# A change to a kernel

A Trainium2 kernel in raw Bass. Each change is traced through the code before it is run; then its result is given, and at the end why.

## The inputs

From the reference program:

~~~python
D_MODEL = 1024
BATCH = 1
SEQ = 512
DEPTH = 2
MIX_WIDTH = D_MODEL
SSM_WIDTH = MIX_WIDTH // 2
POOL_WIDTH = MIX_WIDTH - SSM_WIDTH
SSM_GROUP = 16
SSM_GROUPS = SSM_WIDTH // SSM_GROUP
SSM_STATE = 64
POOL_WINDOWS = (2, 4, 8, 16)
POOL_GROUPS = 4
POOL_GROUP_WIDTH = POOL_WIDTH // POOL_GROUPS
PEER_HEADS = 8
PEER_N_KEYS = 128
PEER_N_EXPERTS = PEER_N_KEYS * PEER_N_KEYS
PEER_KEY_DIM = 256
PEER_HALF = PEER_KEY_DIM // 2
PEER_TOPK = 16
PEER_CHUNK = 128
RMS_EPS = 1e-6
DT_MIN = 1e-3
DT_MAX = 1e-1
kernel_name = 'hybrid_s5_pool_peer'
_drawn_inputs = setup_inputs
def setup_inputs(seed: int = 0) -> dict:
    key = jax.random.key(seed)
    ks = jax.random.split(key, 26)
    f32 = jnp.float32
    def nrm(k, shape, scale):
        return jax.random.normal(k, shape, f32) * scale
    def gain(k, shape):
        return 1.0 + 0.05 * jax.random.normal(k, shape, f32)
    nl, g, p, hh = DEPTH, SSM_GROUPS, SSM_STATE, SSM_GROUP
    x = jax.random.normal(ks[0], (BATCH, SEQ, D_MODEL), f32)
    norm_mix = gain(ks[1], (nl, D_MODEL))
    w_in = nrm(ks[2], (nl, D_MODEL, MIX_WIDTH), D_MODEL ** -0.5)
    a_re = -0.5 + 0.01 * jax.random.normal(ks[3], (nl, g, p), f32)
    a_im = math.pi * jnp.arange(p, dtype=f32) + 0.01 * jax.random.normal(ks[4], (nl, g, p), f32)
    log_dt = jax.random.uniform(ks[5], (nl, g), f32, math.log(DT_MIN), math.log(DT_MAX))
    b_re = nrm(ks[6], (nl, g, p, hh), (2 * hh) ** -0.5)
    b_im = nrm(ks[7], (nl, g, p, hh), (2 * hh) ** -0.5)
    c_re = nrm(ks[8], (nl, g, hh, p), (2 * p) ** -0.5)
    c_im = nrm(ks[9], (nl, g, hh, p), (2 * p) ** -0.5)
    d_skip = nrm(ks[10], (nl, g, hh), 1.0)
    w_glu = nrm(ks[11], (nl, SSM_WIDTH, SSM_WIDTH), SSM_WIDTH ** -0.5)
    b_glu = nrm(ks[12], (nl, SSM_WIDTH), 0.02)
    w_pool = nrm(ks[13], (nl, POOL_GROUPS, POOL_GROUP_WIDTH, POOL_GROUP_WIDTH), POOL_GROUP_WIDTH ** -0.5)
    pool_scale = gain(ks[14], (nl, POOL_WIDTH))
    g_out_ssm = gain(ks[15], (nl, SSM_WIDTH))
    g_out_pool = gain(ks[16], (nl, POOL_WIDTH))
    w_out = nrm(ks[17], (nl, MIX_WIDTH, D_MODEL), MIX_WIDTH ** -0.5)
    norm_ffn = gain(ks[18], (nl, D_MODEL))
    w_q = nrm(ks[19], (nl, D_MODEL, PEER_HEADS * PEER_KEY_DIM), D_MODEL ** -0.5)
    k1 = nrm(ks[20], (nl, PEER_N_KEYS, PEER_HALF), PEER_HALF ** -0.5)
    k2 = nrm(ks[21], (nl, PEER_N_KEYS, PEER_HALF), PEER_HALF ** -0.5)
    u_experts = nrm(ks[22], (nl, PEER_N_EXPERTS, D_MODEL), D_MODEL ** -0.5)
    v_experts = nrm(ks[23], (nl, PEER_N_EXPERTS, D_MODEL), PEER_HEADS ** -0.5)
    norm_final = gain(ks[24], (D_MODEL,))
    return {'x': x, 'norm_mix': norm_mix, 'w_in': w_in, 'a_re': a_re, 'a_im': a_im,
            'log_dt': log_dt, 'b_re': b_re, 'b_im': b_im, 'c_re': c_re, 'c_im': c_im,
            'd_skip': d_skip, 'w_glu': w_glu, 'b_glu': b_glu, 'w_pool': w_pool,
            'pool_scale': pool_scale, 'g_out_ssm': g_out_ssm, 'g_out_pool': g_out_pool,
            'w_out': w_out, 'norm_ffn': norm_ffn, 'w_q': w_q, 'k1': k1, 'k2': k2,
            'u_experts': u_experts, 'v_experts': v_experts, 'norm_final': norm_final}
def setup_inputs(seed=0):
    import zlib
    import numpy as np
    out = dict(_drawn_inputs(seed))
    spreads = {}
    factors = {'a_re': 8.0, 'b_glu': 3.921}
    for name, (base, spread) in spreads.items():
        noise = np.random.default_rng([zlib.crc32(name.encode()), seed]).standard_normal(out[name].shape)
        drawn = base * np.exp(spread * noise) if base else spread * noise
        out[name] = __import__('jax').numpy.asarray(drawn.astype(out[name].dtype))
    for name, factor in factors.items():
        out[name] = (out[name] * factor).astype(out[name].dtype)
    return out
~~~

## The kernel

This version passes the check below. Parts that the changes do not touch are left out, as marked.

~~~python
import math
from contextlib import ExitStack
import concourse.bass as bass
from concourse import mybir
F32 = mybir.dt.float32
I32 = mybir.dt.int32
U32 = mybir.dt.uint32
ALU = mybir.AluOpType
ACT = mybir.ActivationFunctionType
AX_X = mybir.AxisListType.X
P = 128
D = 1024
SEQ = 512
DEPTH = 2
TILES = SEQ // P
STEPS = DEPTH * TILES
KD = D // P
SSM = D // 2
CT = SSM // P
# ... lines 20 to 26 left out
HEADS = 8
KEYS = 128
TOPK = 16
CHOICES = HEADS * TOPK
EXPERTS = KEYS * KEYS
EPS = 1e-6
PAIRS = HEADS // 2
PAIR = 2 * TOPK
SLOTS = 6
WIN_SLOTS = 3
# ... lines 37 to 40 left out
TWO_PI_1 = 6.28125
# ... lines 42 to 48 stand in the diff
B_GLU = D_SKIP + CT
P_SCALE = B_GLU + CT
G_SSM = P_SCALE + CT
# ... lines 52 to 58 stand in the diff
    short = 0
    while (CHOICES - short * (SLOTS - 2)) % SLOTS:
        short += 1
    full = (CHOICES - short * (SLOTS - 2)) // SLOTS
    rounds = [SLOTS] * (full - full // 4) + [SLOTS - 2] * short + [SLOTS] * (full // 4)
    slot_of = [j for n in rounds for j in range(n)]
    last = {j: j - SLOTS for j in range(SLOTS)}
    taken, by_pe, by_dve, turn, turns = -SLOTS, [], [], [], [0] * SLOTS
    for k, j in enumerate(slot_of):
        freed = range(taken, max(taken, last[j] + 1))
        by_dve.append(sum(c in DVE_SUMS for c in freed))
        by_pe.append(len(freed) - by_dve[-1])
        taken = freed.stop
        last[j] = k
# ... lines 73 to 76 left out
def build(nc, x, win, wout, wglu, wpool, wq, keys, params, bc, gffn, gfinal, uv, x_state, out):
    ctx = ExitStack()
    with ctx:
        def sb(name, shape, dt=F32):
            return ctx.enter_context(nc.sbuf_tensor(name, shape, dt))
        def sem(name):
            return ctx.enter_context(nc.semaphore(name))
# ... lines 84 to 87 left out
        keys_sb = sb("keys_sb", [P, 2, KEYS])
# ... lines 89 to 97 left out
        x_pend = sb("x_pend", [P, D])
        x_front = sb("x_front", [P, D])
        h_next = sb("h_next", [P, D])
        hT = sb("hT", [P, KD, P])
        uT = sb("uT", [P, CT, P])
        poolT = sb("poolT", [P, CT, HALO + P])
        work = sb("work", [P, 3 * D])
        tab_c = sb("tab_c", [P, BLOCKS, HALF])
        tab_s = sb("tab_s", [P, BLOCKS, HALF])
        bT = [sb("bT_re", [P, CT, P]), sb("bT_im", [P, CT, P])]
# ... lines 108 to 111 left out
        stat = sb("stat", [P, 24])
# ... lines 113 to 115 left out
        i12 = sb("i12", [P, HEADS, 2, TOPK], U32)
# ... lines 117 to 119 left out
        mhalf = sb("mhalf", [P, TILES - 1])
# ... lines 121 to 123 left out
        bank = ctx.enter_context(nc.psum_tensor("bank", [P, 4, 512], F32))
        ff = ctx.enter_context(nc.psum_tensor("ff", [P, 2, 512], F32))
        win_sb = [work[:, i * D:(i + 1) * D].rearrange("p (k n) -> p k n", k=KD) for i in range(WIN_SLOTS)]
        def piece(a, *shape):
            n = math.prod(shape)
            v = work[:, a:a + n]
            if len(shape) == 2:
                return v.rearrange("p (a b) -> p a b", a=shape[0])
# ... lines 132 to 137 stand in the diff
        weights_in = sem("weights_in")
        wout_in = sem("wout_in")
        wq_in = sem("wq_in")
        x_in = sem("x_in")
        win_in = [sem(f"win_in{i}") for i in range(WIN_SLOTS)]
# ... lines 143 to 145 left out
        dve_own = sem("dve_own")
        act_own = sem("act_own")
# ... lines 148 to 163 left out
        out_sp = sem("out_sp")
# ... lines 165 to 170 stand in the diff
        win_used_sp = sem("win_used_sp")
        projA_act = sem("projA_act")
# ... lines 173 to 198 left out
        qT_pe = sem("qT_pe")
        score_dve = sem("score_dve")
        score_free_pe = sem("score_free_pe")
        e_act = sem("e_act")
# ... lines 203 to 209 stand in the diff
        bdT_dve = sem("bdT_dve")
# ... lines 211 to 213 left out
        def _(sp):
            def load_win(m, layer):
                sp.dma_start(win_sb[m % WIN_SLOTS], win[layer, m]).then_inc(win_in[m % WIN_SLOTS], 16)
            def loads(f, layer, first, begin=False):
                if not begin:
# ... lines 219 to 224 stand in the diff
                src = x_state if layer else x
                row = (f - layer * TILES) * P
                sp.dma_start(x_front[:, :], src[bass.ds(row, P), :]).then_inc(x_in, 16)
                if not begin:
                    sp.wait_ge(front_done_sp, 1)
                    sp.sem_inc(front_done_sp, -1)
# ... lines 231 to 238 stand in the diff
                    sp.dma_start(keys_sb[:, :, :], keys[layer]).then_inc(weights_in, 16)
                    sp.dma_start(gffn_sb[:, :], gffn[layer]).then_inc(weights_in, 16)
                for m in range(WIN_SLOTS, KD):
                    sp.wait_ge(win_used_sp, 1)
                    sp.sem_inc(win_used_sp, -1)
                    load_win(m, layer)
                if first:
                    sp.dma_start(wout_sb[:, :, :], wout[layer]).then_inc(wout_in, 16)
                    sp.dma_start(wq_sb[:, :, :], wq[layer]).then_inc(wq_in, 16)
            def store(s, layer):
                sp.wait_ge(out_sp, 1)
                sp.sem_inc(out_sp, -1)
# ... lines 251 to 258 stand in the diff
                with sp.Fori(s0, s0 + TILES - 1) as s:
# ... lines 260 to 266 left out
            sp.wait_ge(xfront_free_sp, 1)
            sp.sem_inc(xfront_free_sp, -1)
# ... lines 269 to 279 left out
            sp.dma_start(out[(TILES - 1) * P:TILES * P, :], x_pend[:, :]).then_inc(out_stored, 16)
            sp.wait_ge(out_stored, 16 * TILES)
        @block.gpsimd
        def _(pool):
            def power(a, n):
                pool.wait_ge(ms_pool, 1)
# ... lines 286 to 291 stand in the diff
                        pool.wait_ge(idx_pool, 1)
                        pool.sem_inc(idx_pool, -1)
                    if FREED[k]:
                        pool.wait_ge(slot_free_pool, FREED[k])
                        pool.sem_inc(slot_free_pool, -FREED[k])
                    if FREED_DVE[k]:
                        pool.wait_ge(slot_free_by_dve_pool, FREED_DVE[k])
                        pool.sem_inc(slot_free_by_dve_pool, -FREED_DVE[k])
                    nc.gpsimd.indirect_dma_start(
                        out=slots[SLOT_OF[k]][:, :], out_offset=None, in_=uv[:, :],
                        in_offset=bass.IndirectOffsetOnAxis(ap=rows_of[:, k:k + 1], axis=0),
# ... lines 303 to 315 stand in the diff
                    choices(64, CHOICES)
# ... lines 317 to 322 left out
            nc.gpsimd.memset(mhalf[:, :], -0.5)
# ... lines 324 to 327 left out
            pool.sem_inc(consts_pe, 1)
# ... lines 329 to 335 stand in the diff
                s0 = layer * TILES
# ... lines 337 to 341 left out
            power(18, 1)
        @block.scalar
        def _(act):
            def choices(a, b):
                for k in range(a, b):
# ... lines 347 to 352 left out
                    nc.scalar.activation(gelu_sb[:, d:d + 1], dots[:, d:d + 1], ACT.Gelu).then_inc(act_own, 1)
# ... lines 354 to 357 left out
                    act.sem_inc(act_own, -1)
# ... lines 359 to 363 left out
                    nc.scalar.activation(diag[:, DIAG_OF[k], :], ident[:, :], ACT.Copy, scale=dots[:, d:d + 1]).then_inc(diag_pe, 1)
            def setup(layer):
                act.wait_ge(par_in, 16 * (layer + 1))
                nc.scalar.activation(small[:, 0, :], par[:, LOG_DT:LOG_DT + BLOCKS], ACT.Exp).then_inc(set_dve, 1)
                act.wait_ge(set_act, 1)
                act.sem_inc(set_act, -1)
                nc.scalar.activation(small[:, 3, :], small[:, 1, :], ACT.Exp).then_inc(act_own, 1)
                act.wait_ge(act_own, 1)
                act.sem_inc(act_own, -1)
                nc.scalar.activation(small[:, 4, :], small[:, 2, :], ACT.Sin, scale=0.5)
                nc.scalar.activation(small[:, 5, :], small[:, 2, :], ACT.Sin).then_inc(set_dve, 1)
# ... lines 375 to 380 stand in the diff
                nc.scalar.activation(uT[:, :, :], bank[:, 2, :].rearrange("p (a b) -> p a b", a=CT), ACT.Copy).then_inc(act_own, 1)
                act.wait_ge(act_own, 1)
                act.sem_inc(act_own, -1)
                act.sem_inc(uT_pe, 1)
                act.sem_inc(uT_dve, 1)
            def pool_input():
                act.wait_ge(projB_act, 1)
                act.sem_inc(projB_act, -1)
                act.wait_ge(halo_act, 1)
                act.sem_inc(halo_act, -1)
                nc.scalar.activation(poolT[:, :, HALO:], bank[:, 3, :].rearrange("p (a b) -> p a b", a=CT), ACT.Copy).then_inc(act_own, 1)
                act.wait_ge(act_own, 1)
                act.sem_inc(act_own, -1)
                act.sem_inc(poolT_dve, 1)
                act.sem_inc(poolT_pe, 1)
            def gelu_y():
                act.wait_ge(y_act, 1)
                act.sem_inc(y_act, -1)
                nc.scalar.activation(uT[:, :, :], uT[:, :, :], ACT.Gelu).then_inc(y1_pe, 1)
            def glu_gate():
                act.wait_ge(glu_act, 1)
                act.sem_inc(glu_act, -1)
                for n in range(CT):
                    last = nc.scalar.activation(piece(n * P, P), ff[:, 1, n * P:(n + 1) * P], ACT.Sigmoid,
                                                bias=par[:, B_GLU + n:B_GLU + n + 1])
                last.then_inc(sg_dve, 1)
            def square_mixed():
                act.wait_ge(xmid_act, 1)
                act.sem_inc(xmid_act, -1)
                nc.scalar.activation(h_next[:, :], x_front[:, :], ACT.Square, accum_out=stat[:, 10:11]).then_inc(sq_dve, 1)
            def h_turned():
                act.wait_ge(hT2_act, 1)
                act.sem_inc(hT2_act, -1)
                nc.scalar.activation(hT[:, :, :].rearrange("p a b -> p (a b)"),
                                     bank[:, 0:2, :].rearrange("p a b -> p (a b)"), ACT.Copy).then_inc(hT2_pe, 1)
# ... lines 416 to 480 stand in the diff
            glu_gate()
            square_mixed()
            h_turned()
# ... lines 484 to 489 stand in the diff
                    step(s + 1, layer, False, True)
# ... lines 491 to 494 left out
        def _(pe):
            def choices(a, b):
                for k in range(a, b):
                    if k == 0:
                        pe.wait_ge(acc_free_pe, 1)
                        pe.sem_inc(acc_free_pe, -1)
                    if k in DVE_SUMS:
                        continue
                    pe.wait_ge(diag_pe, 1)
                    pe.sem_inc(diag_pe, -1)
                    nc.tensor.matmul(acc[:, 0:512], diag[:, DIAG_OF[k], :], slots[SLOT_OF[k]][:, D:D + 512],
                                     start=k == 0, stop=k == CHOICES - 1, skip_group_check=True).then_inc(diag_free_act, 1)
                    nc.tensor.matmul(acc[:, 512:1024], diag[:, DIAG_OF[k], :], slots[SLOT_OF[k]][:, D + 512:2 * D],
                                     start=k == 0, stop=k == CHOICES - 1, skip_group_check=True).then_inc(slot_free_pool, 1)
                if b == CHOICES:
                    pe.drain().then_inc(acc_dve, 1)
            def turn_maps():
                pe.wait_ge(bd_pe, 1)
                pe.sem_inc(bd_pe, -1)
                for ri in range(2):
                    for q in range(CT):
                        last = nc.tensor.transpose(bank[:, ri, q * P:(q + 1) * P],
                                                   h_next[:, ri * 512 + q * P:ri * 512 + (q + 1) * P], ident[:, :])
                last.then_inc(bdT_dve, 1)
            def turn_x():
                pe.wait_ge(xn_pe, 1)
                pe.sem_inc(xn_pe, -1)
                for k in range(KD):
                    last = nc.tensor.transpose(bank[:, k // 4, (k % 4) * P:(k % 4 + 1) * P],
                                               h_next[:, k * P:(k + 1) * P], ident[:, :])
                last.then_inc(hTp_dve, 1)
            def project(f, m):
# ... lines 527 to 529 left out
                turns = (KD - m % WIN_SLOTS + WIN_SLOTS - 1) // WIN_SLOTS
                pe.wait_ge(win_in[m % WIN_SLOTS], (f * turns + m // WIN_SLOTS + 1) * 16)
# ... lines 532 to 541 stand in the diff
                if q == 0:
# ... lines 543 to 549 left out
                for i in range(4):
                    for ri in range(2):
                        last = nc.tensor.matmul(bank[:, i, ri * P:(ri + 1) * P], bT[ri][32 * i:32 * i + 32, q, :],
                                                uT[32 * i:32 * i + 32, q, :], start=True, stop=True)
                last.then_inc(bu_dve, 1)
            def state_outputs(q):
# ... lines 556 to 558 left out
                for i in range(4):
                    for ri in range(2):
                        last = nc.tensor.matmul(ff[32 * i:32 * i + 32, 0, q * P:(q + 1) * P], cw[ri][:, 4 * q + i, :],
# ... lines 562 to 567 left out
            def glu(n):
# ... lines 569 to 571 left out
                for k in range(CT):
                    last = nc.tensor.matmul(ff[:, 1, n * P:(n + 1) * P], wglu_sb[:, k, n * P:(n + 1) * P], uT[:, k, :],
# ... lines 574 to 576 left out
            def mix_pools(layer, first):
# ... lines 578 to 581 left out
                for g in range(CT):
                    last = nc.tensor.matmul(bank[:, 0, g * P:(g + 1) * P], wpool_sb[:, g, :], hT[:, CT + g, :],
                                            start=True, stop=True)
                last.then_inc(poolmix_dve, 1)
            def project_out(half, n, layer, first):
# ... lines 587 to 592 left out
                for k in range(CT):
                    last = nc.tensor.matmul(dst, hT[:, half * CT + k, :], wout_sb[:, half * CT + k, n * 512:(n + 1) * 512],
# ... lines 595 to 597 left out
            def sums():
                pe.wait_ge(mixA_pe, 1)
                pe.sem_inc(mixA_pe, -1)
                for half, a in ((0, 512), (1, 1536)):
                    for k in range(CT):
                        last = nc.tensor.matmul(bank[:, 1, half:half + 1], work[:, a + k * P:a + (k + 1) * P], ones[:, :],
                                                start=k == 0, stop=k == CT - 1)
                last.then_inc(sums_dve, 1)
            def turn_h():
                pe.wait_ge(h_pe, 1)
                pe.sem_inc(h_pe, -1)
                for k in range(KD):
                    last = nc.tensor.transpose(bank[:, k // 4, (k % 4) * P:(k % 4 + 1) * P],
                                               h_next[:, k * P:(k + 1) * P], ident[:, :])
                last.then_inc(hT2_act, 1)
            def query(h, half):
                for k in range(KD):
                    last = nc.tensor.matmul(bank[:, 2 + h % 2, half * P:(half + 1) * P],
                                            wq_sb[:, k, (2 * h + half) * P:(2 * h + half + 1) * P], hT[:, k, :],
                                            start=k == 0, stop=k == KD - 1)
                if half == 1:
                    last.then_inc(q_act, 1)
            def scores(h, begin=False):
                pe.wait_ge(qT_pe, 1)
                pe.sem_inc(qT_pe, -1)
                if not begin:
# ... lines 624 to 705 stand in the diff
            turn_maps()
            turn_x()
            for m in range(KD):
# ... lines 709 to 723 left out
# ... lines 724 to 733 stand in the diff
# ... lines 734 to 738 left out
        def _(dve):
# ... lines 740 to 742 left out
            def add_row(k):
                dve.wait_ge(scale_dve, 1)
                dve.sem_inc(scale_dve, -1)
                V.scalar_tensor_tensor(x_pend[:, :], slots[SLOT_OF[k]][:, D:2 * D], dots[:, k % DOTS:k % DOTS + 1],
                                       x_pend[:, :], ALU.mult, ALU.add).then_inc(dve_own, 1)
# ... lines 748 to 750 left out
            def choices(s, a, b):
                for k in range(a, b):
                    j = SLOT_OF[k]
                    dve.wait_ge(row_in[j], (s * TURNS[j] + TURN[k] + 1) * 16)
                    V.tensor_tensor_reduce(out=slots[j][:, 0:D], in0=slots[j][:, 0:D], in1=h_dot[:, :],
                                           scale=1.0, scalar=0.0, op0=ALU.mult, op1=ALU.add,
                                           accum_out=dots[:, k % DOTS:k % DOTS + 1]).then_inc(dot_act, 1)
                    if k - SUM_LAG in DVE_SUMS:
                        add_row(k - SUM_LAG)
# ... lines 760 to 775 left out
            def setup(layer):
# ... lines 777 to 845 left out
                flat = uT[:, :, :].rearrange("p a b -> p (a b)")
# ... lines 847 to 896 left out
                dve.wait_ge(bdT_dve, 1)
# ... lines 898 to 913 stand in the diff
                mean_square(2, 0, 1, D)
            def halo(first):
                if first:
# ... lines 917 to 919 left out
                else:
                    V.tensor_copy(poolT[:, :, 0:HALO], poolT[:, :, P:P + HALO]).then_inc(dve_own, 1)
# ... lines 922 to 932 stand in the diff
                gain = par[:, G_MIX:G_MIX + KD].unsqueeze(2).broadcast_to([P, KD, P])
                tt(hT[:, :, :], bank[:, 0:2, :].rearrange("p a (b c) -> p (a b) c", c=P), gain, ALU.mult).then_inc(hT_pe, 1)
            def tabs(q):
                return [t[:, 4 * q:4 * q + 4, :].unsqueeze(2).broadcast_to([P, 4, 2, HALF]) for t in (tab_c, tab_s)]
            def spaces(q):
                a = (q % 2) * D
                return piece(a, 4, 2, HALF), piece(2048, 4, 2, HALF), piece(a + 512, 4, 2, HALF), piece(2560, 4, 2, HALF)
            def scan(q, half):
                re, re_out, im, im_out = spaces(q)
                for i in range(4):
                    b = 4 * q + i
                    decay = small[:, 3, b:b + 1].broadcast_to([P, HALF])
                    V.tensor_tensor_scan(re_out[:, i, half, :], decay, re[:, i, half, :], state[:, 0, b:b + 1],
                                         ALU.mult, ALU.add)
                    last = V.tensor_tensor_scan(im_out[:, i, half, :], decay, im[:, i, half, :], state[:, 1, b:b + 1],
                                                ALU.mult, ALU.add)
                last.then_inc(dve_own, 1)
# ... lines 950 to 972 left out
            def first_half(q):
# ... lines 974 to 981 left out
                for n, (u, v) in enumerate(((zr, c64), (zi, s64), (zr, s64), (zi, c64))):
                    last = tt(hand[:, n, :], u, v, ALU.mult)
# ... lines 984 to 1089 left out
            def square_mixed(layer, first):
                if first:
                    dve.wait_ge(weights_in, 16 * 4 * (layer + 1))
                dve.wait_ge(sq_dve, 1)
                dve.sem_inc(sq_dve, -1)
                mean_square(10, 8, 1, D)
# ... lines 1096 to 1171 left out
            def first_ids(n):
                lookup(n, 0)
                g3 = gates[:, n * PAIR:(n + 1) * PAIR].rearrange("p (h k) -> p h k", h=2)
                tt(g3, best[:, 2 * n:2 * n + 2, :], best[:, 2 * n:2 * n + 2, 0:1].broadcast_to([P, 2, TOPK]), ALU.subtract).then_inc(dve_own, 1)
                dve.wait_ge(dve_own, 1)
                dve.sem_inc(dve_own, -1)
                dve.sem_inc(e_act, 1)
            def second_ids(n, layer):
                lookup(n, 1)
                row0, row1 = piece(MISC + 96, PAIR), piece(MISC + 96 + PAIR, PAIR)
# ... lines 1182 to 1184 left out
                tt(rows_of[:, n * PAIR:(n + 1) * PAIR], row0, row1, ALU.add).then_inc(dve_own, 1)
# ... lines 1186 to 1191 stand in the diff
                V.tensor_reduce(hsum[:, :], g3, AX_X, ALU.add).then_inc(dve_own, 1)
# ... lines 1193 to 1201 left out
            def finished_tiles():
                dve.wait_ge(final_in, 16 * TILES)
                for t in range(TILES - 1):
                    V.tensor_tensor_reduce(out=final[4], in0=final[1 + t], in1=final[1 + t], scale=1.0, scalar=0.0,
                                           op0=ALU.mult, op1=ALU.add, accum_out=stat[:, 20 + t:21 + t]).then_inc(dve_own, 1)
# ... lines 1207 to 1209 left out
            def scale_finished():
                dve.wait_ge(rstd_dve, 1)
                dve.sem_inc(rstd_dve, -1)
                for t in range(TILES - 1):
                    V.scalar_tensor_tensor(final[1 + t], final[1 + t], stat[:, 15 + t:16 + t], final[0],
                                           ALU.mult, ALU.mult).then_inc(dve_own, 1)
                    dve.wait_ge(dve_own, 1)
# ... lines 1217 to 1279 stand in the diff
                    choices(s, 66, CHOICES)
                    return
# ... lines 1282 to 1294 stand in the diff
                    choices(s, c + 2, c + 4)
                    second_half(q)
                    choices(s, c + 4, c + 6)
# ... lines 1298 to 1335 stand in the diff
                V.tensor_scalar(invcnt[:, n, :], iota16[:, :], 1.0, float(w), ALU.add, ALU.min).then_inc(dve_own, 1)
# ... lines 1337 to 1340 left out
            dve.sem_inc(dve_own, -1)
# ... lines 1342 to 1348 stand in the diff
                first_half(q)
# ... lines 1350 to 1359 left out
            square_mixed(0, True)
            normed_mixed()
            for h in range(2):
                top_keys(h)
# ... lines 1364 to 1369 stand in the diff
                with dve.Fori(s0, s0 + TILES - 1) as s:
# ... lines 1371 to 1381 left out
            V.tensor_tensor_reduce(out=h_dot[:, :], in0=x_pend[:, :], in1=x_pend[:, :], scale=1.0,
                                   scalar=0.0, op0=ALU.mult, op1=ALU.add, accum_out=stat[:, 23:24]).then_inc(dve_own, 1)
# ... lines 1384 to 1440 left out
~~~

## The check

Each version is built for the chip and then run in the instruction-level simulator with its race detector on. The run must end, and the outputs must be finite and agree with the reference within bounds. A version can fail by a data race, a semaphore race, a deadlock, NaN or inf, wrong values, a read of memory that it has not written, or a refusal by the build. The simulator fills memory that was never written with NaN and refuses most reads of bytes that still belong to an earlier tile.

## Change 1, to the kernel above

~~~diff
--- before.py
+++ after.py
@@ -42,7 +42,8 @@
 TWO_PI_2 = 0.0019350051879882812
 TWO_PI_3 = 2 * math.pi - TWO_PI_1 - TWO_PI_2
 PI_BELOW = 3.1415925
-QT, REST, CAND, LEFT, HOT, MISC = 1024, 1536, 1792, 2048, 2304, 2816
+REST, CAND, MISC = 2048, 2304, 2816
+HOT, LEFT = CAND, REST
 LAM_RE, LAM_IM, LOG_DT = 0, BLOCKS, 2 * BLOCKS
 G_MIX = 3 * BLOCKS
 D_SKIP = G_MIX + KD
@@ -52,7 +53,7 @@
 G_POOL = G_SSM + CT
 PARAMS = G_POOL + CT
 BC = BLOCKS * GROUP_CH
-DVE_SUMS = (6, 10, 14, 18, 22, 26, 30, 32, 34, 36, 38, 40, 42, 90, 93, 96)
+DVE_SUMS = ()
 SUM_LAG = 2
 DIAG_OF = {k: n % DIAGS for n, k in enumerate(k for k in range(CHOICES) if k not in DVE_SUMS)}
 def slot_plan():
@@ -132,6 +133,9 @@
             if len(shape) == 3:
                 return v.rearrange("p (a b c) -> p a b c", a=shape[0], b=shape[1])
             return v
+        def q_part(head):
+            flat = uT[:, :, :].rearrange("p a b -> p (a b)")
+            return flat[:, 256 * (head % 2):256 * (head % 2 + 1)]
         final_in = sem("final_in")
         par_in = sem("par_in")
         bc_in = sem("bc_in")
@@ -165,6 +169,8 @@
         sq_dve = sem("sq_dve")
         ms_pool = sem("ms_pool")
         rstd_dve = sem("rstd_dve")
+        rstd_act = sem("rstd_act")
+        maps_act = sem("maps_act")
         xn_pe = sem("xn_pe")
         hTp_dve = sem("hTp_dve")
         hT_pe = sem("hT_pe")
@@ -203,7 +209,7 @@
         e_dve = sem("e_dve")
         front_done_sp = sem("front_done_sp")
         xfront_free_sp = sem("xfront_free_sp")
-        xpend_free_dve = sem("xpend_free_dve")
+        xpend_free_act = sem("xpend_free_act")
         set_act = sem("set_act")
         set_dve = sem("set_dve")
         bd_pe = sem("bd_pe")
@@ -219,6 +225,7 @@
                     sp.wait_ge(mix_done_sp, 1)
                     sp.sem_inc(mix_done_sp, -1)
                 load_win(0, layer)
+                load_win(1, layer)
                 if not begin:
                     sp.wait_ge(xfront_free_sp, 1)
                     sp.sem_inc(xfront_free_sp, -1)
@@ -231,8 +238,7 @@
                 if first:
                     sp.dma_start(par[:, :], params[layer]).then_inc(par_in, 16)
                     sp.dma_start(hT[:, :, :].rearrange("p a b -> p (a b)"), bc[layer]).then_inc(bc_in, 16)
-                for m in range(1, WIN_SLOTS):
-                    load_win(m, layer)
+                load_win(2, layer)
                 if first:
                     sp.dma_start(wglu_sb[:, :, :], wglu[layer]).then_inc(weights_in, 16)
                     sp.dma_start(wpool_sb[:, :, :], wpool[layer]).then_inc(weights_in, 16)
@@ -251,8 +257,8 @@
                 row = (s - layer * TILES) * P
                 sp.dma_start(x_state[bass.ds(row, P), :], x_pend[:, :]).then_inc(x_stored, 16)
                 sp.wait_ge(x_stored, (s + 1) * 16)
-                sp.sem_inc(xpend_free_dve, 1)
-            sp.sem_inc(xpend_free_dve, 1)
+                sp.sem_inc(xpend_free_act, 1)
+            sp.sem_inc(xpend_free_act, 1)
             loads(0, 0, True, begin=True)
             for layer in range(DEPTH):
                 s0 = layer * TILES
@@ -286,6 +292,10 @@
                 pool.sem_inc(ms_pool, -1)
                 nc.gpsimd.tensor_tensor(stat[:, a + n:a + 2 * n], stat[:, a:a + n], mhalf[:, 0:n],
                                         ALU.pow).then_inc(rstd_dve, 1)
+            def power_x():
+                pool.wait_ge(ms_pool, 1)
+                pool.sem_inc(ms_pool, -1)
+                nc.gpsimd.tensor_tensor(stat[:, 1:2], stat[:, 0:1], mhalf[:, 0:1], ALU.pow).then_inc(rstd_act, 1)
             def choices(a, b):
                 for k in range(a, b):
                     if k % PAIR == 0:
@@ -303,13 +313,13 @@
                     ).then_inc(row_in[SLOT_OF[k]], 16)
             def step(more):
                 if more:
-                    choices(0, 14)
-                    power(0, 1)
-                    choices(14, 95)
+                    choices(0, 17)
+                    power_x()
+                    choices(17, 95)
                     power(4, 2)
-                    choices(95, 103)
+                    choices(95, 101)
                     power(8, 1)
-                    choices(103, CHOICES)
+                    choices(101, CHOICES)
                 else:
                     choices(0, 64)
                     power(12, TILES - 1)
@@ -329,7 +339,7 @@
             pool.sem_inc(consts_act, 1)
             pool.sem_inc(consts_dve, 1)
             pool.sem_inc(slot_free_pool, SLOTS)
-            power(0, 1)
+            power_x()
             power(4, 2)
             power(8, 1)
             for layer in range(DEPTH):
@@ -375,6 +385,20 @@
             def square_x(f):
                 act.wait_ge(x_in, 16 * (f + 1))
                 nc.scalar.activation(h_next[:, :], x_front[:, :], ACT.Square, accum_out=stat[:, 2:3]).then_inc(sq_dve, 1)
+            def keep_x():
+                act.wait_ge(xpend_free_act, 1)
+                act.sem_inc(xpend_free_act, -1)
+                nc.scalar.activation(x_pend[:, :], x_front[:, :], ACT.Copy).then_inc(act_own, 1)
+                act.wait_ge(act_own, 1)
+                act.sem_inc(act_own, -1)
+                act.sem_inc(xfront_free_sp, 1)
+            def normed(first):
+                if first:
+                    act.wait_ge(maps_act, 1)
+                    act.sem_inc(maps_act, -1)
+                act.wait_ge(rstd_act, 1)
+                act.sem_inc(rstd_act, -1)
+                nc.scalar.activation(h_next[:, :], x_front[:, :], ACT.Copy, scale=stat[:, 1:2]).then_inc(xn_pe, 1)
             def ssm_input():
                 act.wait_ge(projA_act, 1)
                 act.sem_inc(projA_act, -1)
@@ -416,65 +440,67 @@
             def query(h):
                 act.wait_ge(q_act, 1)
                 act.sem_inc(q_act, -1)
-                nc.scalar.activation(piece(QT + 256 * (h % 2), 256), bank[:, 2 + h % 2, 0:256], ACT.Copy).then_inc(qT_pe, 1)
+                nc.scalar.activation(q_part(h), bank[:, 2 + h % 2, 0:256], ACT.Copy).then_inc(qT_pe, 1)
             def exp_scores(n):
                 act.wait_ge(e_act, 1)
                 act.sem_inc(e_act, -1)
                 nc.scalar.activation(gates[:, n * PAIR:(n + 1) * PAIR], gates[:, n * PAIR:(n + 1) * PAIR], ACT.Exp).then_inc(e_dve, 1)
             def step(f, layer_f, first, more):
                 choices(0, 3)
+                exp_scores(1)
+                keep_x()
+                choices(3, 4)
+                query(4)
+                choices(4, 9)
+                query(5)
+                choices(9, 11)
+                if more:
+                    square_x(f)
+                choices(11, 14)
+                query(6)
+                choices(14, 16)
+                exp_scores(2)
+                if more and not first:
+                    normed(False)
+                choices(16, 19)
+                query(7)
+                choices(19, 26)
+                exp_scores(3)
+                if not more:
+                    choices(26, CHOICES)
+                    return
+                if first:
+                    setup(layer_f)
+                    normed(True)
+                choices(26, 36)
+                ssm_input()
+                choices(36, 43)
+                pool_input()
+                choices(43, 81)
+                gelu_y()
+                choices(81, 87)
+                glu_gate()
+                choices(87, 97)
+                square_mixed()
+                choices(97, 103)
+                h_turned()
+                choices(103, 106)
+                query(0)
+                choices(106, 109)
+                query(1)
+                choices(109, 116)
                 query(2)
-                choices(3, 7)
+                choices(116, 117)
+                exp_scores(0)
+                choices(117, 121)
                 query(3)
-                if more:
-                    choices(7, 8)
-                    square_x(f)
-                    choices(8, 10)
-                else:
-                    choices(7, 10)
-                query(4)
-                choices(10, 14)
-                query(5)
-                choices(14, 15)
-                exp_scores(1)
-                choices(15, 17)
-                query(6)
-                choices(17, 21)
-                query(7)
-                choices(21, 22)
-                exp_scores(2)
-                choices(22, 29)
-                exp_scores(3)
-                if more:
-                    choices(29, 31)
-                    if first:
-                        setup(layer_f)
-                    choices(31, 36)
-                    ssm_input()
-                    choices(36, 42)
-                    pool_input()
-                    choices(42, 80)
-                    gelu_y()
-                    choices(80, 86)
-                    glu_gate()
-                    choices(86, 99)
-                    square_mixed()
-                    choices(99, 106)
-                    h_turned()
-                    choices(106, 110)
-                    query(0)
-                    choices(110, 113)
-                    query(1)
-                    choices(113, 120)
-                    exp_scores(0)
-                    choices(120, CHOICES)
-                else:
-                    choices(29, CHOICES)
+                choices(121, CHOICES)
             act.wait_ge(consts_act, 1)
             act.sem_inc(consts_act, -1)
             act.sem_inc(diag_free_act, DIAGS - 1)
             square_x(0)
             setup(0)
+            normed(True)
             ssm_input()
             pool_input()
             gelu_y()
@@ -484,6 +510,8 @@
             query(0)
             query(1)
             exp_scores(0)
+            query(2)
+            query(3)
             for layer in range(DEPTH):
                 s0 = layer * TILES
                 with act.Fori(s0, s0 + TILES - 1) as s:
@@ -532,10 +560,10 @@
                 for k in range(KD):
                     last = nc.tensor.matmul(bank[:, 2 + m // CT, (m % CT) * P:(m % CT + 1) * P],
                                             win_sb[m % WIN_SLOTS][:, k, :], hT[:, k, :], start=k == 0, stop=k == KD - 1)
-                    if k == 0 and 1 <= m <= KD - WIN_SLOTS:
-                        last.then_inc(win_used_sp, 1)
-                if m == CT - 1:
-                    last.then_inc(projA_act, 1)
+                    if k == 0 and m == CT:
+                        last.then_inc(projA_act, 1)
+                if m < KD - WIN_SLOTS:
+                    last.then_inc(win_used_sp, 1)
                 if m == KD - 1:
                     last.then_inc(projB_act, 1)
             def state_inputs(q):
@@ -624,82 +652,91 @@
                     pe.wait_ge(score_free_pe, 1)
                     pe.sem_inc(score_free_pe, -1)
                 for half in range(2):
-                    a = QT + 256 * (h % 2) + half * P
-                    last = nc.tensor.matmul(ff[:, h % 2, half * P:(half + 1) * P], work[:, a:a + P], keys_sb[:, half, :],
+                    last = nc.tensor.matmul(ff[:, h % 2, half * P:(half + 1) * P], q_part(h)[:, half * P:(half + 1) * P], keys_sb[:, half, :],
                                             start=True, stop=True)
                 last.then_inc(score_dve, 1)
             def step(f, layer_f, first, more):
                 at = 0
-                for h in range(2, HEADS):
-                    c = (7 * (h - 2) + 1) // 2
+                for h in range(4, HEADS):
+                    c = 5 * (h - 4)
                     choices(at, c)
+                    if h > 4:
+                        scores(h - 1)
                     query(h, 0)
-                    choices(c, c + 1)
-                    if h > 2:
-                        scores(h - 1)
-                    choices(c + 1, c + 2)
+                    choices(c, c + 2)
                     query(h, 1)
                     at = c + 2
-                choices(at, 22)
+                choices(at, 18)
+                if more and not first:
+                    turn_x()
+                choices(18, 20)
                 scores(HEADS - 1)
                 if not more:
-                    choices(22, CHOICES)
+                    choices(20, CHOICES)
                     return
+                choices(20, 24)
                 if first:
-                    choices(22, 28)
                     turn_maps()
                     turn_x()
-                else:
-                    choices(22, 24)
-                    turn_x()
-                    choices(24, 29)
-                at = 28 if first else 29
-                for m in range(KD):
-                    c = 29 + (3 * m) // 2
+                at = 24
+                for m, c in enumerate((24, 26, 31, 33, 35, 38, 40, 42)):
                     choices(at, c)
                     project(f, m)
                     at = c
-                choices(at, 43)
+                choices(at, 44)
                 state_inputs(0)
-                at = 43
+                at = 44
                 for q in range(1, 4):
-                    choices(at, 40 + 8 * q)
+                    choices(at, 42 + 8 * q)
                     state_inputs(q)
-                    choices(40 + 8 * q, 45 + 8 * q)
+                    choices(42 + 8 * q, 47 + 8 * q)
                     state_outputs(q - 1)
-                    at = 45 + 8 * q
-                choices(at, 75)
+                    at = 47 + 8 * q
+                choices(at, 77)
                 state_outputs(3)
-                choices(75, 80)
+                choices(77, 82)
                 mix_pools(layer_f, first)
-                choices(80, 82)
+                choices(82, 83)
                 for n in range(CT):
                     glu(n)
-                    choices(82 + n, 83 + n)
+                    choices(83 + n, 84 + n)
                 project_out(1, 0, layer_f, first)
-                choices(86, 88)
+                choices(87, 89)
                 project_out(1, 1, layer_f, first)
-                choices(88, 90)
+                choices(89, 91)
                 sums()
                 project_out(0, 0, layer_f, first)
-                choices(90, 92)
+                choices(91, 92)
                 project_out(0, 1, layer_f, first)
-                choices(92, 104)
+                choices(92, 102)
                 turn_h()
-                choices(104, 106)
+                choices(102, 104)
                 if first:
                     pe.wait_ge(wq_in, 16 * (layer_f + 1))
                 pe.wait_ge(hT2_pe, 1)
                 pe.sem_inc(hT2_pe, -1)
                 query(0, 0)
+                choices(104, 105)
                 query(0, 1)
-                choices(106, 109)
+                choices(105, 107)
                 query(1, 0)
+                scores(0)
+                choices(107, 108)
                 query(1, 1)
-                scores(0)
-                choices(109, 112)
+                choices(108, 111)
                 scores(1)
-                choices(112, CHOICES)
+                choices(111, 112)
+                query(2, 0)
+                choices(112, 114)
+                query(2, 1)
+                choices(114, 117)
+                scores(2)
+                query(3, 0)
+                choices(117, 119)
+                query(3, 1)
+                choices(119, 122)
+                scores(3)
+                choices(122, CHOICES)
             pe.wait_ge(consts_pe, 1)
             pe.sem_inc(consts_pe, -1)
             pe.sem_inc(acc_free_pe, 1)
@@ -724,10 +761,10 @@
             pe.wait_ge(hT2_pe, 1)
             pe.sem_inc(hT2_pe, -1)
             pe.wait_ge(wq_in, 16)
-            for h in range(2):
+            for h in range(4):
                 query(h, 0)
                 query(h, 1)
-                scores(h, begin=True)
+                scores(h, begin=h < 2)
             for layer in range(DEPTH):
                 s0 = layer * TILES
                 with pe.Fori(s0, s0 + TILES - 1) as s:
@@ -898,16 +935,10 @@
                 dve.sem_inc(bdT_dve, -1)
                 for ri in range(2):
                     V.tensor_copy(bT[ri][:, :, :].rearrange("p a b -> p (a b)"), bank[:, ri, :])
+                dve.sem_inc(maps_act, 1)
                 V.memset(state[:, :, :], 0.0).then_inc(dve_own, 1)
                 dve.wait_ge(dve_own, 1)
                 dve.sem_inc(dve_own, -1)
-            def keep_x():
-                dve.wait_ge(xpend_free_dve, 1)
-                dve.sem_inc(xpend_free_dve, -1)
-                V.tensor_copy(x_pend[:, :], x_front[:, :]).then_inc(dve_own, 1)
-                dve.wait_ge(dve_own, 1)
-                dve.sem_inc(dve_own, -1)
-                dve.sem_inc(xfront_free_sp, 1)
             def square_x():
                 dve.wait_ge(sq_dve, 1)
                 dve.sem_inc(sq_dve, -1)
@@ -922,11 +953,6 @@
                     dve.wait_ge(dve_own, 1)
                     dve.sem_inc(dve_own, -1)
                 dve.sem_inc(halo_act, 1)
-            def normed(f):
-                dve.wait_ge(rstd_dve, 1)
-                dve.sem_inc(rstd_dve, -1)
-                dve.wait_ge(x_in, 16 * (f + 1))
-                V.tensor_scalar(h_next[:, :], x_front[:, :], stat[:, 1:2], None, ALU.mult).then_inc(xn_pe, 1)
             def turned_x():
                 dve.wait_ge(hTp_dve, 1)
                 dve.sem_inc(hTp_dve, -1)
@@ -1186,6 +1212,7 @@
                 dve.wait_ge(dve_own, 1)
                 dve.sem_inc(dve_own, -1)
                 dve.sem_inc(idx_pool, 1)
+            def share_gates(n):
                 dve.wait_ge(e_dve, 1)
                 dve.sem_inc(e_dve, -1)
                 g3 = gates[:, n * PAIR:(n + 1) * PAIR].rearrange("p (h k) -> p h k", h=2)
@@ -1217,63 +1244,46 @@
                     dve.sem_inc(dve_own, -1)
                 dve.sem_inc(final_sp, 1)
             def step(s, layer_s, f, layer_f, first, more):
+                choices(s, 0, 2)
+                first_ids(1)
+                choices(s, 2, 4)
+                second_ids(1, layer_s)
+                share_gates(1)
+                choices(s, 4, 7)
+                top_keys(4)
+                choices(s, 7, 9)
+                top_pairs(4)
+                choices(s, 9, 12)
+                top_keys(5)
+                choices(s, 12, 13)
                 if more:
-                    choices(s, 0, 3)
-                    keep_x()
-                    choices(s, 3, 6)
-                else:
-                    keep_x()
-                    choices(s, 0, 6)
-                top_keys(2)
-                choices(s, 6, 8)
-                top_pairs(2)
-                choices(s, 8, 10)
-                top_keys(3)
-                if more:
-                    choices(s, 10, 11)
                     square_x()
-                    choices(s, 11, 12)
-                else:
-                    choices(s, 10, 12)
-                top_pairs(3)
-                choices(s, 12, 13)
-                top_keys(4)
-                choices(s, 13, 15)
-                first_ids(1)
-                choices(s, 15, 16)
-                top_pairs(4)
-                choices(s, 16, 17)
-                top_keys(5)
-                choices(s, 17, 19)
-                second_ids(1, layer_s)
-                if more and not first:
-                    choices(s, 19, 20)
-                    normed(f)
-                    choices(s, 20, 21)
-                else:
-                    choices(s, 19, 21)
+                choices(s, 13, 14)
                 top_pairs(5)
-                choices(s, 21, 22)
+                choices(s, 14, 15)
+                first_ids(2)
+                choices(s, 15, 17)
                 top_keys(6)
+                choices(s, 17, 18)
+                second_ids(2, layer_s)
+                share_gates(2)
+                choices(s, 18, 19)
+                top_pairs(6)
+                choices(s, 19, 22)
+                top_keys(7)
                 choices(s, 22, 23)
-                first_ids(2)
-                choices(s, 23, 24)
-                top_pairs(6)
-                choices(s, 24, 25)
-                top_keys(7)
-                choices(s, 25, 26)
-                second_ids(2, layer_s)
-                choices(s, 26, 27)
                 if more and not first:
                     turned_x()
                 top_pairs(7)
-                choices(s, 27, 29)
+                choices(s, 23, 25)
                 first_ids(3)
-                choices(s, 29, 31)
+                choices(s, 25, 26)
                 second_ids(3, layer_s)
                 dve.sem_inc(front_done_sp, 1)
+                choices(s, 26, 27)
+                share_gates(3)
                 if not more:
-                    choices(s, 31, 60)
+                    choices(s, 27, 60)
                     finished_tiles()
                     choices(s, 60, 66)
                     scale_finished()
@@ -1282,13 +1292,12 @@
                 if first:
                     setup(layer_f)
                     halo(True)
-                    normed(f)
                     turned_x()
                 else:
                     halo(False)
-                choices(s, 31, 44)
+                choices(s, 27, 46)
                 for q in range(4):
-                    c = 44 + 8 * q
+                    c = 46 + 8 * q
                     turn_back(q)
                     choices(s, c, c + 2)
                     first_half(q)
@@ -1298,38 +1307,47 @@
                     turn_forth(q)
                     if q < 3:
                         choices(s, c + 6, c + 8)
-                choices(s, 74, 75)
+                choices(s, 76, 77)
                 skip()
-                choices(s, 75, 78)
+                choices(s, 77, 79)
                 ssm_output()
                 windows()
-                choices(s, 78, 79)
+                choices(s, 79, 80)
                 pooled(first)
-                choices(s, 79, 84)
+                choices(s, 80, 85)
                 pool_output()
-                choices(s, 84, 88)
+                choices(s, 85, 89)
                 gated()
-                choices(s, 88, 92)
+                choices(s, 89, 92)
                 head_squares()
-                choices(s, 92, 97)
+                choices(s, 92, 96)
                 residual()
-                choices(s, 97, 100)
+                choices(s, 96, 98)
                 square_mixed(layer_f, first)
-                choices(s, 100, 103)
+                choices(s, 98, 101)
                 normed_mixed()
-                choices(s, 103, 112)
+                choices(s, 101, 109)
                 top_keys(0)
-                choices(s, 112, 114)
+                choices(s, 109, 111)
                 top_pairs(0)
-                choices(s, 114, 116)
+                choices(s, 111, 113)
                 top_keys(1)
-                choices(s, 116, 117)
+                choices(s, 113, 115)
                 top_pairs(1)
-                choices(s, 117, 119)
+                choices(s, 115, 116)
                 first_ids(0)
-                choices(s, 119, 121)
+                choices(s, 116, 118)
                 second_ids(0, layer_f)
-                choices(s, 121, CHOICES)
+                share_gates(0)
+                choices(s, 118, 120)
+                top_keys(2)
+                choices(s, 120, 122)
+                top_pairs(2)
+                choices(s, 122, 124)
+                top_keys(3)
+                choices(s, 124, 126)
+                top_pairs(3)
+                choices(s, 126, CHOICES)
             dve.wait_ge(consts_dve, 1)
             dve.sem_inc(consts_dve, -1)
             for n, w in enumerate(WINDOWS):
@@ -1342,7 +1360,6 @@
             square_x()
             setup(0)
             halo(True)
-            normed(0)
             turned_x()
             for q in range(4):
                 turn_back(q)
@@ -1364,6 +1381,10 @@
                 top_pairs(h)
             first_ids(0)
             second_ids(0, 0)
+            share_gates(0)
+            for h in range(2, 4):
+                top_keys(h)
+                top_pairs(h)
             handover()
             for layer in range(DEPTH):
                 s0 = layer * TILES
~~~

### Trace

1. The diff, in order.
 - Constants: QT is gone. REST=LEFT=2048, CAND=HOT=2304, MISC=2816, all in `work`. `DVE_SUMS` becomes empty.
 - `q_part` puts the query halves in `uT`.
 - New semaphores are `rstd_act` and `maps_act`; `xpend_free_dve` becomes `xpend_free_act`.
 - SP loads window 1 right after window 0, and window 2 after `front_done_sp`.
 - Pool has `power_x` (stat col 1, `rstd_act`) and shifted choice counts.
 - ACT gains `keep_x` (x_front to x_pend) and `normed` (x_front to h_next), and has a reordered `step`.
 - PE moves `projA_act` to m=4, k=0 and `win_used_sp` to the end of m<5. Heads 2 and 3 move to the end of the step.
 - DVE loses `keep_x` and `normed`, increments `maps_act` in `setup`, splits off `share_gates`, and reorders `step`.

2. Windows. Refills m=3..7 make five waits, and `if m < KD - WIN_SLOTS` gives five increments (m=0..4). The increment of m=0 sits on its last matmul, so slot 0 is fully read before m=3 is loaded into it. At m=1 the same holds for slot 1 and m=4. Counts and order hold.

3. `projA_act` on the first matmul of m=4: ACT then reads bank 2. The Trainium skill's tensor engine page says matmuls complete in program order, so m=3 has landed. m=4 to 7 write bank 3, a different bank. No instruction gets both increments, since one is at k=0 and the other at k=7.

4. Window 1 is loaded to columns 1024..2047 before `front_done_sp`. Front scratch is now REST 2048..2303, CAND/HOT from 2304, and MISC 2816. The query parts have left `work`. Nothing printed in the front touches 1024..2047. The place of the `mix_done_sp` increment is left out. The bodies of `top_keys`, `top_pairs` and `lookup` are left out too, so the aliasing inside them is not judged.

5. `q_part` slots and the query banks. ACT `query(h)` overwrites half h%2 of `uT`; was `scores(h-2)` finished? PE at the tail issues query 0, query(1,0), scores 0, query(1,1), scores 1, query 2, scores 2, query 3, scores 3. `q_act` for head 2 comes after scores 0, and for head 3 after scores 1. In the next step head 4 comes after scores 2, and head 7 (c=15) after scores 5 and 6. Bank 2+h%2 is rewritten only after `scores(h-2)` waited `qT_pe`, which is the completion of ACT's read. `ssm_input` writes `uT` after `projA_act`, behind scores 7 on PE. DVE `setup` uses `uT` as `flat`, after `top_keys(7)` consumed the last scores. All ordered.

6. `keep_x` on ACT. SP posts `xpend_free_act` once initially and once after each waited store. ACT waits for it, copies, waits on `act_own`, then frees x_front. Eight steps give eight `xfront_free_sp` increments against seven loads and the final wait. Balanced.

7. `normed` on ACT. `power_x` posts `rstd_act` in the prologue and in each step with `more`, and ACT waits the same number of times. `maps_act` is posted once per `setup` (two) and consumed by `normed(True)` (two). The scale is a [P,1] SBUF operand, which is legal. For h_next, ACT's earlier Square is behind `sq_dve`, DVE, `ms_pool`, Pool and `rstd_act`, so its write is complete.

8. What does `maps_act` itself guarantee? DVE runs `dve.wait_ge(bdT_dve, 1)`, then two copies `V.tensor_copy(bT[ri]..., bank[:, ri, :])`, then `dve.sem_inc(maps_act, 1)`, and only afterwards the memset with `dve_own` and its wait. The copies carry no increment, and no wait stands between them and the `sem_inc`. For h_next this suffices: the PE transposes that read it are behind `bdT_dve`.

9. For banks 0 and 1 it needs following. After `maps_act`, ACT executes `normed(True)`; its other wait, `rstd_act`, comes from the DVE `square_x` before `setup`, so it adds no later edge. ACT writes h_next and posts `xn_pe`. PE `turn_x` waits only for `xn_pe` and transposes into `bank[:, k // 4, ...]`: k=0..3 into bank 0, k=4..7 into bank 1. Those are the banks the DVE copies read.

10. Does the `sem_inc` stand behind the copies' completion? The Trainium skill's PSUM page states that a sequencer instruction waits only for earlier instructions to be dispatched, so its increment is no completion signal. The kernel's `halo` and ACT's `ssm_input` put an own-semaphore wait before such an increment; here it is missing. The removed DVE `normed` came after the memset's `dve_own` wait, so the old `xn_pe` followed the copies. The memset wait still exists, but after `maps_act`, so it orders nothing for ACT or PE through that increment. In the prologue PE goes from `turn_maps()` straight to `turn_x()` with no wait on DVE. The same happens in the step with `first`. The bank reads and the transposes are unordered.

11. Deadlock in the new step orders. DVE does choices 0,1, `first_ids(1)`, choices 2,3, then `share_gates(1)`, needing ACT `exp_scores(1)` after choices(0,3). Dots 0..2 exist by then, and the store behind `xpend_free_act` does not stand before that exp. ACT query(4) needs PE's query at choice 2, with diags 0,1 already made. In the prologue ACT's `setup(0)` precedes `normed(True)`, and DVE `setup` needs only ACT's setup, PE `turn_maps` and SP's loads behind `par_in` and `bc_in`. No cycle appears.

12. Weighing. The one fault on printed lines is the early `maps_act`: DVE reads of banks 0 and 1 against PE transposes into them, ordered by nothing, first met in the prologue. ACT's 1024-wide activation may usually hide it in time, so values could come out right, but the race detector looks at ordering. The forecast is a data race on PSUM.

Verdict before the run: it fails with a data race (chance of passing: 8 in 100).

### Result

The version failed with a data race.

~~~text
PsumBankConflict: PSUM bank conflict (core 0): PE WRITE(bank) and the earlier DVE READ(bank) both use PSUM bank 2, partitions 0-31, and nothing orders them: the earlier instruction is DVE instruction #85 and engine PE is only synchronized with DVE instructions through #84.
Prior Instruction I-12913 : DVE TensorCopy out=[dt.float32@bT_re_set:[[512, 128], [1, 512]]] in=[dt.float32@bank_set:[[2048, 128], [1, 512]]] 
Current Instruction I-8938 :  PE Matmult out=[dt.float32@bank_set:[[2048, 128], [1, 128]]] in=[dt.float32@ident_set:[[128, 128], [1, 128]], dt.float32@h_next_set:[[1024, 128], [1, 128]]] start_tensor_calc=True stop_tensor_calc=True is_transpose=True tile_size=(128, 128) tile_position=(0, 0) 
~~~

## Trying a fix

Step 10 of the trace found it. DVE #85 is the `bT_re` copy out of `bank[:, 0, :]`; PE, known past only #84, starts `turn_x` there. Bank 2 is the message's PSUM number. The increment of `maps_act` has to follow the existing `dve_own` wait, as in `halo`.

~~~diff
--- before.py
+++ after.py
@@ -936,8 +936,8 @@
                 for ri in range(2):
                     V.tensor_copy(bT[ri][:, :, :].rearrange("p a b -> p (a b)"), bank[:, ri, :])
+                V.memset(state[:, :, :], 0.0).then_inc(dve_own, 1)
+                dve.wait_ge(dve_own, 1)
+                dve.sem_inc(dve_own, -1)
                 dve.sem_inc(maps_act, 1)
-                V.memset(state[:, :, :], 0.0).then_inc(dve_own, 1)
-                dve.wait_ge(dve_own, 1)
-                dve.sem_inc(dve_own, -1)
             def square_x():
                 dve.wait_ge(sq_dve, 1)
~~~

The memset follows both copies on DVE, so its awaited completion covers them, and `maps_act` carries that through ACT's `normed(True)` and `xn_pe` to PE. Counts stay at two increments and two waits, and the wait needs nothing from ACT, so no cycle arises. What remains is a second fault behind the first, in the reordered step or in left-out bodies; the printed lines show none. Chance of passing: 85 in 100.

The patched version passed the check.

The run confirms that posting `maps_act` after the memset's `dve_own` wait satisfies the check; the patched version was not run on a chip. The patch cures the fault and keeps the whole change.

## Why change 1 failed

The deciding rule is from the Trainium skill's PSUM page: a sequencer instruction waits only for earlier instructions to be dispatched, so its increment is no completion signal. Before the change, DVE's `normed` came after the memset's `dve_own` wait, so `xn_pe` followed the copies. A chip is exposed too: the same page says TensorE writing and VectorE reading one bank and quadrant at once raises `PSUM_COLLISION`, and the reads mostly return wrong data.

The trace in hindsight. The forecast of a data race on PSUM was right, and steps 8 to 10 decided it. The recounts hold: five refills against m=0 to 4, and eight `xfront_free_sp` increments against seven loads and the final wait. Step 4 stopped at left-out bodies, and step 5's claim about `top_keys(7)` leans on one. Step 12's remark that the activation "may usually hide it in time" is a guess. The patched version keeps the new windows, `q_part` and the step orders, so this check found no fault in them there; that says nothing about the chip.

To carry over. When work moves to another engine behind a new standalone `sem_inc`, check that every earlier read or write of a buffer or PSUM bank reused downstream is complete before the reuse: by a completion wait or an explicit drain before that increment, or by another awaited edge that reaches the reuse. A completion wait that comes after the increment orders nothing through that increment.
